# A change to a kernel

A Trainium2 kernel in raw Bass. Each change is traced through the code before it is run; then its result is given, and at the end why.

## The inputs

From the reference program:

~~~python
D_MODEL = 1024
BATCH = 1
SEQ = 256
DEPTH = 1
GRID_W = 64
CTX_LEN = 256
MLA_HEADS = 8
MLA_Q_RANK = 256
MLA_KV_RANK = 256
MLA_NOPE = 64
MLA_ROPE = 32
MLA_V = 64
MLA_SCALE = (MLA_NOPE + MLA_ROPE) ** -0.5
Q_BLOCK = 128
RET_HEADS = 4
RET_DK = 128
RET_DV = 128
RET_CHUNK = 128
D_FF = 2816
CONV_WIDTH = 3
ROPE_BASE = 10000.0
EPS = 1e-6
MLA_WIDTH = MLA_HEADS * MLA_V
RET_WIDTH = RET_HEADS * RET_DV
MIX_WIDTH = MLA_WIDTH + RET_WIDTH
IN_SIZES = (MLA_Q_RANK, MLA_KV_RANK, MLA_ROPE, RET_HEADS * RET_DK, RET_HEADS * RET_DK, RET_WIDTH, RET_WIDTH)
IN_SPLITS = tuple(int(v) for v in np.cumsum(IN_SIZES)[:-1])
IN_COLS = int(sum(IN_SIZES))
CHUNK = 64
D_MIX = D_MODEL
SWA_HEAD_DIM = 64
SWA_HEADS = (D_MIX // 2) // SWA_HEAD_DIM
SWA_KV_HEADS = 2
SWA_WIDTH = SWA_HEADS * SWA_HEAD_DIM
SWA_KV_WIDTH = SWA_KV_HEADS * SWA_HEAD_DIM
WINDOW = 128
WINDOW_CHUNKS = WINDOW // CHUNK
HGRN_HEAD_DIM = 128
HGRN_WIDTH = D_MIX - SWA_WIDTH
D_IN = sum(IN_SIZES_2)
MEM_LEN = 256
def setup_inputs(seed=0):
    out = dict(first_inputs(seed))
    for name, value in second_inputs(seed + 1).items():
        if name != "x":
            out[name + "_2"] = value
    return out
def setup_inputs(seed=0):
    import zlib
    import numpy as np
    out = dict(_drawn_inputs(seed))
    spreads = {}
    factors = {'g_norm1': 7.161,
     'g_q': 8.0,
     'g_kv': 8.0,
     'g_ret': 8.0,
     'g_norm2': 6.408,
     'conv_b': 6.005,
     'sinks_2': 64.0,
     'hgrn_lb_2': 5.966}
    for name, (base, spread) in spreads.items():
        noise = np.random.default_rng([zlib.crc32(name.encode()), seed]).standard_normal(out[name].shape)
        drawn = base * np.exp(spread * noise) if base else spread * noise
        out[name] = __import__('jax').numpy.asarray(drawn.astype(out[name].dtype))
    for name, factor in factors.items():
        out[name] = (out[name] * factor).astype(out[name].dtype)
    return out
~~~

## The kernel

This version passes the check below. Parts that the changes do not touch are left out, as marked.

~~~python
import math
from contextlib import ExitStack
import concourse.bass as bass
import numpy as np
from concourse import mybir
F32 = mybir.dt.float32
F32R = mybir.dt.float32r
U32 = mybir.dt.uint32
ALU = mybir.AluOpType
ACT = mybir.ActivationFunctionType
AX_X = mybir.AxisListType.X
P = 128
D = 1024
KD = D // P
T = 2
# ... lines 16 to 20 left out
MLA_H, NOPE, ROPE = 8, 64, 32
DQ = NOPE + ROPE
MLA_SCALE = DQ ** -0.5
# ... lines 24 to 33 left out
UNIT = 1024
NRAW = 6
NSPLIT = 3
C_ID = 0
# ... lines 38 to 49 left out
C_SWA = C_E1
# ... lines 51 to 53 left out
def constants():
# ... lines 55 to 81 left out
    for t in range(T):
# ... lines 83 to 85 left out
        at = C_SWA + t * P
# ... lines 87 to 168 left out
for _name, _, _n in NORMS:
# ... lines 170 to 175 left out
SLOT = {name: n for n, name in enumerate(SLOT_NAMES)}
POW_COLS = {**{f"{name}{t}": 1 for name in ("mixpost", "xpost", "ffnpost") for t in range(T)}, "ret": 8, "hgrn": 8, "final": 4}
ROUNDS = ([("mla", t, h) for t in range(T) for h in range(MLA_H)]
# ... lines 179 to 187 left out
GAIN_OF = {"mem": "g_mem_2", "cq": "g_q", "ckv": "g_kv", "ckvc": "g_kv", "mix": "g_mix_pre_2",
# ... lines 189 to 196 left out
PROBS = {"mla": 2, "swa": 4, "x": 4}
LATE_FIRST = {"wout0": (4, 6, 0, 2)}
PAIRS_FIRST = {"o": (2, 3, 0, 1)}
def copied_by_dve(kind, n):
    return kind != "mla" and n % 2 == 1
# ... lines 202 to 209 stand in the diff
    return (kind, t, h // per), h % per, h % per == per - 1
def build(nc, a, const, out):
    panels = plan_panels(a)
    units, units_of, summed = [], {name: [] for name, *_ in panels}, []
    def add_unit(name, k0, nk, cols, sources, kind):
        units_of[name].append(len(units))
        units.append((name, k0, nk, cols, sources))
        summed.append(kind == "sum")
    sums = [(name, k0, nk, cols, sources, kind) for p in SUMMED for name, kind, kt, nk, cols, sources in panels
            if name == f"ada{p}" for k0 in range(0, kt, nk)]
    for name, kind, kt, nk, cols, sources in panels:
        if kind == "sum":
            continue
        for other, n in EARLIER.get(name, ()):
            _, kind_, _, nk_, cols_, sources_ = next(x for x in panels if x[0] == other)
            add_unit(other, n * nk_, nk_, cols_, sources_, kind_)
        for n, k0 in enumerate(LATE_FIRST.get(name, range(0, kt, nk))):
            if any((name, n) in early for early in EARLIER.values()):
                continue
            add_unit(name, k0, nk, cols, sources, kind)
            for _ in range(SUMS_BESIDE.get((name, n), 0)):
                add_unit(*sums.pop(0))
    assert not sums
    last_unit = {name: us[-1] for name, us in units_of.items()}
# ... lines 234 to 239 stand in the diff
        n = sum(x < u for x in split_units) + NSPLIT - 1 - held
        return split_units[min(n, len(split_units) - 1)] + 1
    with ExitStack() as ctx:
        base = (nc.sbuf_base + 63) // 64 * 64
        at = [base]
        top = [0]
        def sb(name, shape, dt=F32):
            nbytes = (int(np.prod(shape[1:])) * 4 + 31) // 32 * 32
            t = nc.alloc_sbuf_tensor_at(name, shape, dt, offset=at[0])
            at[0] += nbytes
            top[0] = max(top[0], at[0])
            return t
        raw = [sb(f"raw{i}", [P, UNIT]) for i in range(NRAW)]
        w_hi = [sb(f"w_hi{i}", [P, UNIT], F32R) for i in range(NSPLIT)]
        w_lo = [sb(f"w_lo{i}", [P, UNIT], F32R) for i in range(NSPLIT)]
        res = sb("res", [P, T, D])
        row = sb("row", [P, T, D])
        h_at = at[0]
        hT_hi = sb("hT_hi", [P, KD, TOK], F32R)
        hT_lo = sb("hT_lo", [P, KD, TOK], F32R)
# ... lines 260 to 264 left out
        ident = k0[:, C_ID:C_ID + P]
# ... lines 266 to 289 left out
        at[0] = prob_at
        rstate = sb("rstate", [P, 2, 512])
        rtmp = sb("rtmp", [P, 2, 512])
        at[0] = epoch
# ... lines 294 to 296 left out
        at[0] = c_parts_at
# ... lines 298 to 314 left out
        at[0] = shared
# ... lines 316 to 321 left out
        at[0] = after_hc
# ... lines 323 to 328 left out
        at[0] = after_hc
# ... lines 330 to 333 left out
        at[0] = after_rows
# ... lines 335 to 339 left out
        at[0] = decay_at
        kT1 = sb("kT1", [P, MLA_H // 2, 2 * TOK])
        assert at[0] <= after_ret
        at[0] = after_ret
# ... lines 344 to 347 left out
        at[0] = h_at
# ... lines 349 to 351 left out
        at[0] = h_at
        kT0 = sb("kT0", [P, MLA_H // 2, 2 * TOK])
        kT = (kT0, kT1)
        at[0] = epoch + 4 * (C_END - C_E1 + 3 * D)
# ... lines 356 to 362 left out
        at[0] = epoch
# ... lines 364 to 372 left out
        qs_at = at[0]
# ... lines 374 to 385 left out
        end = at[0]
        at[0] = qs_at
        sxqT = sb("sxqT", [P, KD, TOK])
        at[0] = qs_at
        mix_row = sb("mix_row", [P, T, D])
# ... lines 391 to 397 stand in the diff
            return ctx.enter_context(nc.semaphore(name))
        raw_landed = [sem(f"raw_landed{i}") for i in range(NRAW)]
        w_hi_ready = sem("w_hi_ready")
        unit_ready = sem("unit_ready")
        w_used = sem("w_used")
# ... lines 403 to 431 left out
        ssq_ready = sem("ssq_ready")
        var_ready = sem("var_ready")
        rstd_ready = sem("rstd_ready")
# ... lines 435 to 440 stand in the diff
        decay_exp_ready = sem("decay_exp_ready")
        xi_ready = sem("xi_ready")
        qx_ready = sem("qx_ready")
# ... lines 444 to 449 left out
        res_ready = sem("res_ready")
# ... lines 451 to 466 left out
        def ready(eng, name):
            b, n = place[name]
            eng.wait_ge(filled[b], n + 1)
        def emptied(eng, name):
            b, n = place[name]
            eng.wait_ge(freed[b], n + 1)
        def ps(name):
            return bank[place[name][0]]
        def free(ins, name):
            ins.then_inc(freed[place[name][0]], 1)
        def vec(name, k=None):
            g, c, n = VEC[name]
            return vcol[g][:, c:c + n] if k is None else vcol[g][:, c + k:c + k + 1]
        def multiplied(eng, i):
            group, _, last = group_of(ROUNDS[i])
            if last:
                ready(eng, ("o",) + group)
            else:
                eng.wait_ge(pv_done, sum(not group_of(r)[2] for r in ROUNDS[:i + 1]))
# ... lines 486 to 495 left out
        def unit_view(t, u):
            _, _, nk, cols, _ = units[u]
            return t[:, 0:nk * cols]
# ... lines 499 to 503 left out
        def released(eng, u):
            if u in ends:
                ready(eng, ("end", units[u][0]))
            else:
                eng.wait_ge(w_used, inner[u])
# ... lines 509 to 558 left out
        RES = {"wout": 4, "down": 8, "final": 10, "mixpost": 14, "xpost": 18, "ffnpost": 22}
# ... lines 560 to 570 left out
        def _(pe):
            def claim(name, b):
                if uses[b]:
                    pe.wait_ge(freed[b], uses[b])
                place[name] = (b, uses[b])
                uses[b] += 1
                return bank[b]
            def fill(ins, name):
                ins.then_inc(filled[place[name][0]], 1)
            small = [0]
            def next_small():
                small[0] += 1
                return 4 + small[0] % 4
            side = [0]
            def next_side():
                side[0] ^= 1
                return 2 * side[0]
            def three(o, xh, xl, yh, yl, first, last, skip=False):
                pe.matmul(o, xh, yh, start=first, stop=False, skip_group_check=skip)
# ... lines 590 to 614 stand in the diff
                                               v == u and kk == nk - 1)
                                if v == u:
                                    fill(ins, use)
                                elif use == outs[-1]:
                                    ins.then_inc(w_used, 1)
                        yield
                        continue
                    first_k = units[u][1]
                    pe.wait_ge(unit_ready, u + 1)
                    hi, lo = halves_of_unit(u, nk)
                    final = u == last_unit[name]
                    begin = u == first_unit[name]
# ... lines 627 to 632 stand in the diff
                        if final:
                            fill(ins, use)
                    if not final:
                        ins.then_inc(w_used, 1)
                    yield
# ... lines 638 to 644 stand in the diff
                elif b is None:
                    b = next_side()
                for t in range(T):
                    outs.append((name, t))
                    claim(outs[-1], b + t)
                if ctxT is not None:
                    side[0] = 1
                    for t in range(T):
                        outs.append((name, T + t))
                        claim(outs[-1], b + 2 + t)
                def step(k, use, hi, lo, first, last):
                    t = use[1]
# ... lines 657 to 663 stand in the diff
                run(cols_steps(*args))
            def cols_steps(name, xh, xl, before=None):
                outs = [(name, 0), (name, 1)]
                b = next_side()
                for j in range(2):
                    claim(outs[j], b + j)
                def step(k, use, hi, lo, first, last):
                    for n in range(2):
                        c = (2 * use[1] + n) * P
                        o = ps(use)[:, n * TOK:(n + 1) * TOK]
                        f = first and n == 0
                        pe.matmul(o, hi[:, c:c + P], xh[:, k, :], start=f, stop=False, skip_group_check=True)
                        pe.matmul(o, hi[:, c:c + P], xl[:, k, :], start=False, stop=False, skip_group_check=True)
                        ins = pe.matmul(o, lo[:, c:c + P], xh[:, k, :], start=False, stop=last,
                                        skip_group_check=True)
                    return ins
                yield from panel(name, outs, step, before)
            def turn(name, wait_src=None, pairs=None, banks=None):
                src = turn_src(name)
                kt = next(x[1] for x in TURNS if x[0] == name)
                if name in UNSCALED:
                    pass
                elif wait_src is None:
                    rows_scaled(pe, name)
                else:
                    wait_src()
                if name in UNSCALED:
                    ps_ = list(pairs or range(kt // 2))
                    for p in ps_:
                        claim(("turn", name, p), banks[p % 2] if banks else next_small())
                    for t in range(T):
                        if t:
                            keep_busy(ps(("turn", name, ps_[0]))[:, P:2 * P], BUSY.get(name, 0))
                        for p in ps_:
                            pe.wait_ge(res_ready, RES[BEFORE[name]] - 2 * T + 2 * t + p // 2 + 1)
                            o = ps(("turn", name, p))
                            for kk in range(2):
                                c = (kk * T + t) * P
                                ins = pe.transpose(o[:, c:c + P], src(t, 2 * p + kk), ident)
                            if t == T - 1:
                                fill(ins, ("turn", name, p))
                    return
                for p in pairs or range(kt // 2):
                    use = ("turn", name, p)
                    o = claim(use, banks[p % 2] if banks else next_small())
                    for kk in range(2):
                        for t in range(T):
                            c = (kk * T + t) * P
                            ins = pe.transpose(o[:, c:c + P], src(t, 2 * p + kk), ident)
                    fill(ins, use)
            def turn_before(name):
                done = set()
                def before(k):
                    if k // 2 not in done:
                        done.add(k // 2)
                        turned(pe, name, k // 2)
                return before
# ... lines 721 to 735 left out
                def step(k, use, hi, lo, first, last):
                    pe.matmul(ps(use)[:, :], c_parts[:, k, :], hi, start=first, stop=False)
                    return pe.matmul(ps(use)[:, :], c_parts[:, k, :], lo, start=False, stop=last)
# ... lines 739 to 741 left out
            def sum_spread(p, b=None):
# ... lines 743 to 745 left out
                pe.wait_ge(unit_ready, last_unit[f"ada{p}"] + 1)
# ... lines 747 to 897 left out
            def attend(kind, work=(), between=None):
                rounds = [r for r in ROUNDS if r[0] == kind]
                start = ROUND[rounds[0]]
                def score(r):
                    i = ROUND[r]
                    _, t, h = r
# ... lines 904 to 936 left out
                def times_values(r):
                    i = ROUND[r]
                    _, t, h = r
# ... lines 940 to 945 left out
                    nk = key_tiles(kind, t)
# ... lines 947 to 980 left out
            def mixed(kind, sem_):
                for t in range(T):
                    emptied(pe, ("o", kind, t, 0))
                if sem_ is not None:
# ... lines 985 to 994 left out
            def ffn(up, down, pre, gen):
                run(cols_steps(f"{up}0", hT_hi, hT_lo, turn_before(pre)))
                for p in range(1, NFF):
                    cols_panel(f"{up}{p}", hT_hi, hT_lo)
                def before(k):
                    if k % 2 == 0:
                        pe.wait_ge(act_lo_ready, NFF * gen + k // 2 + 1)
                for p in range(2):
                    steps = rows_steps(f"{down}{p}", act_hi, act_lo, None if p else before)
                    for _ in range(8):
# ... lines 1005 to 1011 stand in the diff
                    for t in range(T):
                        emptied(pe, (f"gu{p}", t))
                    for kk in range(2):
                        for t in range(T):
# ... lines 1016 to 1024 stand in the diff
                        turn_product(p - 1)
                    run(steps)
                def before(k):
                    if k % 2 == 0:
                        emptied(pe, ("product", k // 2))
                steps = rows_steps("dn0", act_hi, act_lo, before)
                next(steps)
                next(steps)
                turn_product(NFF - 1)
                run(steps)
                rows_panel("dn1", act_hi, act_lo)
# ... lines 1036 to 1054 left out
            def step(k, use, hi, lo, first, last):
                c = slice(use[1] * P, (use[1] + 1) * P)
                o = ps(use)[:, 0:TOK]
                pe.matmul(o, hi[:, c], hT_hi[:, k, :], start=first, stop=False)
                pe.matmul(o, hi[:, c], hT_lo[:, k, :], start=False, stop=False)
                return pe.matmul(o, lo[:, c], hT_hi[:, k, :], start=False, stop=last)
# ... lines 1061 to 1181 left out
            def x_work():
                for n in range(6):
                    yield
                turn("xo", lambda: crossed(0), range(2), (0, 3))
                yield
                next(wo0)
# ... lines 1188 to 1194 stand in the diff
            next(wo1)
# ... lines 1196 to 1202 stand in the diff
            sp.dma_start(ident, const[:, C_ID:C_ID + P]).then_inc(in_ident, 16)
            for u, (name, k0, nk, cols, sources) in enumerate(units):
                slot = u % NRAW
                if u >= NRAW:
                    sp.wait_ge(unit_ready, u - NRAW + 1)
                dst = unit_view(raw[slot], u).rearrange("p (k n) -> p k n", k=nk)
                for c0, width, matrix, m0 in sources:
                    src = matrix[k0 * P:(k0 + nk) * P, m0:m0 + width].rearrange("(k p) n -> p k n", p=P)
                    sp.dma_start(dst[:, :, c0:c0 + width], src).then_inc(raw_landed[slot], 16)
# ... lines 1212 to 1219 left out
                for t in range(T):
                    if u == (2, 3)[t]:
                        sp.dma_start(res[:, t, :], a["x"][t * P:(t + 1) * P, :]).then_inc(in_x[t], 16)
                if u == first_unit["rq"]:
                    sp.dma_start(in_ctx[:, :, :], a["ctx"].rearrange("(t p) d -> p t d", p=P)).then_inc(in_ctxx, 16)
                if u == last_unit["qa"]:
                    sp.wait_ge(res_ready, RES["down"])
# ... lines 1227 to 1235 left out
            for p in range(2):
                sp.wait_ge(res_ready, RES["ffnpost"] - 2 * T + 3 * p + 1)
                sp.dma_start(out[0, P * p:P * p + P, 512 * p:512 * p + 512],
                             res[:, p, 512 * p:512 * p + 512]).then_inc(stored, 16)
            sp.wait_ge(stored, 16 * 2 * T)
        @block.gpsimd
        def _(pool):
# ... lines 1243 to 1251 left out
        def _(act):
            steps = [0]
            def step(ins):
                steps[0] += 1
                ins.then_inc(act_step, 1)
            def settle():
                act.wait_ge(act_step, steps[0])
            fed = [0]
            def feed(name, held=0):
                feed_units(reach(last_unit[name] + 1 if name else 0, held))
            def feed_units(stop):
                while fed[0] < min(stop, len(units)):
                    u = fed[0]
                    fed[0] += 1
                    if summed[u]:
# ... lines 1267 to 1275 stand in the diff
                while summed[n]:
                    n += 1
                feed_units(n + 1 if stop is None else min(n + 1, stop))
            for name, _ in VEC_GROUPS[0]:
# ... lines 1280 to 1291 left out
            def scale_row(name, src, dst):
                act.wait_ge(rstd_ready, POW[name] + 1)
                act.activation(dst, src, ACT.Copy, scale=rstd[:, SLOT[name], 1:2]).then_inc(row_ready_act, 1)
            def turn(name, after=None, pairs=None):
                kt = next(x[1] for x in TURNS if x[0] == name)
                hi, _, c = turn_dst(name)
                limit = reach(last_unit[after] + 1, 1) if after else 0
                if name in GAIN_OF:
                    emptied(act, ("vec", VEC[GAIN_OF[name]][0]))
                for p in pairs or range(kt // 2):
                    if p != 1:
                        feed_one(limit)
                    use = ("turn", name, p)
                    dst = hi[:, 2 * p:2 * p + 2, c:c + TOK]
                    if name in SHIFTED:
                        emptied(act, use)
                        act.activation(dst, fbuf[:, p % 2, :, :], ACT.Copy).then_inc(turn_hi, 1)
                        continue
                    ready(act, use)
                    if name in GAIN_OF:
                        act.activation(hi[:, 2 * p, c:c + TOK], ps(use)[:, 0:TOK], ACT.Copy,
                                       scale=vec(GAIN_OF[name], 2 * p))
                        act.activation(hi[:, 2 * p + 1, c:c + TOK], ps(use)[:, TOK:2 * TOK], ACT.Copy,
                                       scale=vec(GAIN_OF[name], 2 * p + 1)).then_inc(turn_hi, 1)
                    else:
                        act.activation(dst, ps(use)[:, :].rearrange("p (k t) -> p k t", k=2),
                                       ACT.Copy).then_inc(turn_hi, 1)
            def full(name, p):
# ... lines 1320 to 1322 left out
                before = turn_lo_at[name, p] - 2
                if before > 0:
                    act.wait_ge(turn_lo, before)
                for kk in range(2):
                    gain, shift = gain_shift(name, 2 * p + kk)
                    ins = act.activation(fbuf[:, p % 2, kk, :], ps(use)[:, kk * TOK:(kk + 1) * TOK], ACT.Identity,
                                         scale=gain, bias=shift)
# ... lines 1330 to 1334 left out
            act.activation(csilu[:, 0, :], vec("c"), ACT.Silu).then_inc(csilu_ready, 1)
            act.activation(csilu[:, 1, :], vec("c_ctx"), ACT.Silu).then_inc(csilu_ready, 1)
            act.wait_ge(csilu_ready, 2)
            for i in range(2):
                act.activation(c_parts[:, :, 64 * i:64 * i + 32],
                               csilu[:, i, :].unsqueeze(2).broadcast_to([P, KD, 32]), ACT.Copy).then_inc(c_hi_ready, 1)
# ... lines 1341 to 1413 left out
            for d in range(2):
                for h in range(RH):
                    act.activation(wctx[:, d, h, :], k1[:, C_WEXP - C_RCOS + 2 * d:C_WEXP - C_RCOS + 2 * d + 2],
                                   ACT.Exp, scale=lgam[:, 4 * d + h:4 * d + h + 1]).then_inc(wctx_ready, 1)
# ... lines 1418 to 1432 left out
            for h in range(RH):
                for d in range(2):
                    c = (C_XF, C_XB)[d] - C_RCOS
                    act.activation(xi[d][:, h, :], k1[:, c:c + TOK], ACT.Exp,
                                   scale=lgam[:, 4 * d + h:4 * d + h + 1]).then_inc(xi_ready, 1)
# ... lines 1438 to 1491 left out
            def attend(kind, events={}):
                scale = {"mla": MLA_SCALE, "swa": 1.0, "x": None}[kind]
# ... lines 1494 to 1496 left out
                def exponentials(r):
                    i = ROUND[r]
                    _, t, h = r
# ... lines 1500 to 1502 left out
                    before = i - PROBS[kind]
# ... lines 1504 to 1507 left out
                    ins = act.activation(prob_of(i)[:, 0:n], src, ACT.Exp, bias=nmax[:, i, 1:2],
                                         scale=xscale[:, 0, t:t + 1] if kind == "x" else scale,
# ... lines 1510 to 1539 left out
            def square_gated(panel_name, name, extra=False):
                for p in range(2):
# ... lines 1542 to 1547 left out
                    for t in range(T):
# ... lines 1549 to 1551 left out
                        act.wait_ge(res_ready, RES[panel_name] - 2 * T + T * p + t + 1)
# ... lines 1553 to 1564 left out
            for p in range(NFF):
# ... lines 1566 to 1568 left out
                for s in range(2):
# ... lines 1570 to 1573 left out
                    for j in range(2):
                        ch = KF * s + 2 * p + j
                        act.activation(conv[:, p % 2, s, j, :], ps(use)[:, j * TOK:(j + 1) * TOK], ACT.Identity,
                                       scale=vec("conv_w1", ch), bias=vec("conv_b", ch)).then_inc(conv_ready, 1)
# ... lines 1578 to 1583 left out
                act.activation(act_hi[:, 2 * p:2 * p + 2, :], prod[:, p % 2, :, :], ACT.Copy).then_inc(act_hi_ready, 1)
# ... lines 1585 to 1587 left out
            act.activation(mix_row[:, 1, :], row[:, 1, :], ACT.Copy, scale=rs12[:, 1:2]).then_inc(row_ready_act, 1)
            turn("mix", "wk1")
            act.wait_ge(res_ready, RES["down"])
# ... lines 1591 to 1626 left out
            act.activation(e_b[:, :, :], bmid[:, :, :], ACT.Exp, scale=-1.0).then_inc(hexp_ready, 1)
# ... lines 1628 to 1656 left out
            attend("swa", {1: [decay_last], 2: [decay_first], 3: [lambda: copy_row("ih", hi_row)],
                           6: [copy_kz], 7: [lambda: copy_row("gh", hg)], 13: [lambda: squares_of(0)],
                           15: [open_gate, lambda: squares_of(1), lambda: copy_row("wv0", Vx[:, :, 0:512])]})
            turn("o2", None, range(2))
# ... lines 1661 to 1670 stand in the diff
                for t in range(T):
                    act.wait_ge(res_ready, RES[after] - 2 * T + 2 * (t + 1))
                    square(name, 0, t, res[:, t, :])
            square_out("wout2_", "mixpost")
            feed_units(last_unit["wv1"] + 1)
# ... lines 1676 to 1686 left out
            act.wait_ge(xscale_ready, 2)
            attend("x", {3: [lambda: prepare("wo0", 1)], 4: [lambda: prepare("wo0", 2)],
                         7: [lambda: turn("xo", None, range(2))]})
# ... lines 1690 to 1697 stand in the diff
                ready(act, use)
                act.activation(act_hi[:, 2 * p:2 * p + 2, :], ps(use)[:, :].rearrange("p (k t) -> p k t", k=2),
                               ACT.Copy).then_inc(act_hi_ready, 1)
            act.wait_ge(rstd_ready, POW["ffnpre"] + 1)
            for p in range(NFF):
                feed_units(last_unit[f"gu{p}"] + 1)
# ... lines 1704 to 1706 left out
                for t in range(T):
# ... lines 1708 to 1710 left out
                    act.activation(sg[:, p % 2, t, :], ps((f"gu{p}", t))[:, 0:TOK], ACT.Silu,
                                   scale=rstd[:, SLOT["ffnpre"], t:t + 1]).then_inc(sg_ready, 1)
# ... lines 1713 to 1715 left out
            for p in range(2):
                act.wait_ge(res_ready, RES["ffnpost"] - 2 * T + p + 2)
                act.dma_start(out[0, P * p:P * p + P, 512 * (1 - p):512 * (1 - p) + 512],
                              res[:, p, 512 * (1 - p):512 * (1 - p) + 512]).then_inc(stored, 16)
        @block.vector
        def _(dve):
            steps = [0]
            def step(ins):
                steps[0] += 1
                ins.then_inc(dve_step, 1)
            def settle():
                dve.wait_ge(dve_step, steps[0])
# ... lines 1728 to 1730 left out
            def accumulate(u, ks=None):
                name, k0, nk, cols, _ = units[u]
                chunk = int(name[3:])
                acc = sum_of(chunk)
                dve.wait_ge(raw_landed[u % NRAW], landed[u])
                for k in ks or range(k0, k0 + nk):
# ... lines 1737 to 1751 left out
                    else:
                        ins.then_inc(unit_ready, 1)
            def feed_units(stop):
                while fed[0] < min(stop, len(units)):
                    u = fed[0]
                    fed[0] += 1
                    if summed[u]:
                        if units[u][1]:
                            dve.wait_ge(unit_ready, u)
                        k0, nk = units[u][1:3]
                        accumulate(u, range(k0 + 1, k0 + nk) if units[u - 1][0].startswith("down") else None)
                        continue
                    if units[u][0].startswith("down") and u + 1 < len(units) and summed[u + 1]:
                        if units[u + 1][1]:
                            dve.wait_ge(unit_ready, u)
# ... lines 1767 to 1774 stand in the diff
                dve.wait_ge(ssq_ready, c + T * parts)
                if parts == 1:
                    dve.tensor_scalar(var[:, n, 0:T], ssq[:, c:c + T], 1.0 / w, EPS, ALU.mult,
# ... lines 1778 to 1796 left out
            def turn(name, after=None, pairs=None, events={}):
                kt = next(x[1] for x in TURNS if x[0] == name)
                hi, lo, c = turn_dst(name)
                scaled = name in SHIFTED
                limit = reach(last_unit[after] + 1, 1) if after else 0
                def full(p):
                    use = ("turn", name, p)
                    ready(dve, use)
                    before = turn_lo_at[name, p] - 2 if p >= 2 else turn_lo_at[name, 0] - 1
                    if before:
                        dve.wait_ge(turn_lo, before)
# ... lines 1808 to 1814 left out
                def rest(p):
# ... lines 1816 to 1818 left out
                    if scaled:
                        dve.tensor_tensor(l, fbuf[:, p % 2, :, :], h.bitcast(F32), ALU.subtract).then_inc(turn_lo, 1)
# ... lines 1821 to 1844 left out
                free(dve.tensor_copy(vcol[g][:, :], ps(("vec", g))[:, 0:n]), ("vec", g))
# ... lines 1846 to 1848 left out
            for i in range(2):
                dve.tensor_tensor(c_parts[:, :, 64 * i + 32:64 * i + 64],
                                  csilu[:, i, :].unsqueeze(2).broadcast_to([P, KD, 32]),
                                  c_parts[:, :, 64 * i:64 * i + 32].bitcast(F32), ALU.subtract).then_inc(c_lo_ready, 1)
            feed(None)
            def spread(p):
# ... lines 1855 to 1931 left out
            for i in range(2):
                dve.tensor_tensor(lbc[:, 1 + i, :], lb[:, i * HH:(i + 1) * HH], lbc[:, 0, :],
                                  ALU.subtract).then_inc(lb_in_ready, 1)
# ... lines 1935 to 2077 left out
            def attend(kind, events={}, ahead={}):
# ... lines 2079 to 2081 left out
                def maxima(r):
                    i = ROUND[r]
                    _, t, h = r
# ... lines 2085 to 2132 left out
            def divide(r):
                kind, t, _ = r
                group, n, _ = group_of(r)
# ... lines 2136 to 2158 left out
            def gated(name, g):
                for p in range(2):
                    feed(f"{name}{p}", p)
                    for t in range(T):
# ... lines 2163 to 2173 left out
                        dve.tensor_tensor(res[:, t, c], res[:, t, c], o, ALU.add).then_inc(res_ready, 1)
                        if name == "down":
                            dve.wait_ge(res_ready, RES["down"] - 2 * T + T * p + t + 1)
                            dve.tensor_tensor(row[:, t, c], res[:, t, c], g_final[:, c], ALU.mult).then_inc(xg_ready, 1)
                            if p == 0:
                                feed_units(fed[0] + 1)
            def prenorm(name, after, ahead=None):
# ... lines 2181 to 2183 left out
                dve.wait_ge(res_ready, RES[after])
# ... lines 2185 to 2194 left out
            for p in range(NFF):
# ... lines 2196 to 2223 left out
                dve.tensor_tensor(act_lo[:, 2 * p:2 * p + 2, :], prod[:, p % 2, :, :],
                                  act_hi[:, 2 * p:2 * p + 2, :].bitcast(F32), ALU.subtract).then_inc(act_lo_ready, 1)
# ... lines 2226 to 2237 left out
            for t in range(T):
                dve.tensor_scalar(res[:, t, :], row[:, t, :], rstd[:, SLOT["final"], t:t + 1], None,
                                  ALU.mult).then_inc(res_ready, 1)
# ... lines 2241 to 2263 left out
            dve.tensor_tensor(by_chunk(bmid), by_chunk(cum), at_position(CH // 2 - 1), ALU.subtract).then_inc(cum_ready, 1)
            feed_units(first_unit["kva"] + 1)
            dve.tensor_tensor(by_chunk(logf), at_position(CH - 1), by_chunk(cum), ALU.subtract).then_inc(cum_ready, 1)
# ... lines 2267 to 2335 left out
            settle()
            for t in range(T):
                emptied(dve, ("ho", t))
# ... lines 2339 to 2344 stand in the diff
                    c = slice(512 * p, 512 * p + 512)
# ... lines 2346 to 2363 stand in the diff
                        emptied(dve, (f"{panel_name}{p}", t))
                        dve.scalar_tensor_tensor(res[:, t, half], row[:, t, half], rstd[:, r, t:t + 1],
                                                 res[:, t, half], ALU.mult, ALU.add).then_inc(res_ready, 1)
                        if name == "mixpost" and t == T - 1 and p == 0:
                            feed_units(last_unit["wv1"] + 1)
            postnorm("mixpost", "wout2_", 0)
            turn("xpre", "wv1")
            feed("wv1")
            copy_row("wv1", Vx[:, :, 512:])
# ... lines 2373 to 2378 left out
            feed("wq1", 1)
            attend("x", {3: [lambda: prepare("wo0", 1)], 4: [lambda: prepare("wo0", 2)],
                         7: [lambda: turn("xo", None, range(2))]})
# ... lines 2382 to 2389 stand in the diff
                use = ("product", p)
                dve.wait_ge(act_hi_ready, NFF + p + 1)
                free(dve.tensor_tensor(act_lo[:, 2 * p:2 * p + 2, :],
                                       ps(use)[:, :].rearrange("p (k t) -> p k t", k=2),
                                       act_hi[:, 2 * p:2 * p + 2, :].bitcast(F32), ALU.subtract), use)
            for p in range(NFF):
                feed_units(last_unit[f"gu{p}"] + 1)
# ... lines 2397 to 2402 left out
                    free(dve.scalar_tensor_tensor(prod_row(p, t), ps(use)[:, TOK:], rstd[:, SLOT["ffnpre"], t:t + 1],
                                                  sg[:, p % 2, t, :], ALU.mult, ALU.mult), use)
# ... lines 2405 to 2425 left out
~~~

## The check

Each version is built for the chip and then run in the instruction-level simulator with its race detector on. The run must end, and the outputs must be finite and agree with the reference within bounds. A version can fail by a data race, a semaphore race, a deadlock, NaN or inf, wrong values, a read of memory that it has not written, or a refusal by the build. The simulator fills memory that was never written with NaN and refuses most reads of bytes that still belong to an earlier tile.

## Change 1, to the kernel above

~~~diff
--- before.py
+++ after.py
@@ -202,8 +202,11 @@
 SWA_DENSE = (0, 1, 2, 3, 4, 5, 6, 9, 11, 13, 15)
 def swa_units(n):
     return LEAD["swa"] + sum(r < n for r in SWA_DENSE)
-BUSY = {"start": 17, "spread": 8,  "ffnpre": 14, "gu0": 8}
-BY_ROW_TILE = ("wout2_1", "wo1", "dn1")
+BUSY = {"start": 17, "spread": 8, }
+BY_ROW_TILE = {"wout2_1": 2, "wo1": 3, "dn1": 2}
+HEAD = 3
+FRONT_HI = [(t, k) for t in range(T) for k in range(KD)]
+FRONT_LO = ([(0, k) for k in range(6)] + [(1, k) for k in range(6)] + [(0, 6), (0, 7), (1, 6), (1, 7)])
 def group_of(r):
     kind, t, h = r
     per = 2 if kind == "x" else 8
@@ -234,6 +237,11 @@
     first_unit = {name: us[0] for name, us in units_of.items()}
     split_units = [u for u in range(len(units)) if not summed[u]]
     split_of = {u: n for n, u in enumerate(split_units)}
+    apart = units_of["gu0"][:HEAD]
+    ring = [u for u in split_units if u not in apart]
+    slot_of = {u: n % NSPLIT for n, u in enumerate(ring)}
+    slot_of.update({u: NSPLIT + n for n, u in enumerate(apart)})
+    slot_before = {u: ring[n - NSPLIT] for n, u in enumerate(ring) if n >= NSPLIT}
     ends = set(last_unit.values())
     inner = np.cumsum([u not in ends and not summed[u] for u in range(len(units))]).tolist()
     def reach(u, held=0):
@@ -391,7 +399,12 @@
         at[0] = end
         Vx = sb("Vx", [P, T, D])
         assert at[0] >= ffn_end
+        kx_at = at[0]
         KxT = sb("KxT", [P, KD, TOK])
+        for where in (qs_at, end, kx_at):
+            at[0] = where
+            w_hi.append(sb(f"w_hi{len(w_hi)}", [P, UNIT], F32R))
+            w_lo.append(sb(f"w_lo{len(w_lo)}", [P, UNIT], F32R))
         assert top[0] <= nc.sbuf_usable_end, (top[0], nc.sbuf_usable_end)
         bank = [ctx.enter_context(nc.psum_tensor(f"bank{i}", [P, 512], F32)) for i in range(8)]
         def sem(name):
@@ -435,6 +448,8 @@
         row_ready = sem("row_ready")
         turn_hi = sem("turn_hi")
         turn_lo = sem("turn_lo")
+        front_hi = sem("front_hi")
+        front_lo = sem("front_lo")
         ret_row_ready = sem("ret_row_ready")
         wctx_ready = sem("wctx_ready")
         decay_ready = sem("decay_ready")
@@ -590,25 +605,52 @@
                 pe.matmul(o, xh, yl, start=False, stop=False, skip_group_check=skip)
                 return pe.matmul(o, xl, yh, start=False, stop=last, skip_group_check=skip)
             def halves_of_unit(u, nk):
-                slot = split_of[u] % NSPLIT
+                slot = slot_of[u]
                 return (unit_view(w_hi[slot], u).rearrange("p (k n) -> p k n", k=nk),
                         unit_view(w_lo[slot], u).rearrange("p (k n) -> p k n", k=nk))
             def keep_busy(o, n):
                 for _ in range(n):
                     pe.transpose(o, ident, ident)
-            def panel(name, outs, step, before=None):
+            def front_ready(t, k):
+                if k % 4 == 3:
+                    emptied(pe, ("front", t, k // 4))
+                else:
+                    n = FRONT_LO.index((t, k)) + 1
+                    pe.wait_ge(front_lo, sum(x % 4 != 3 for _, x in FRONT_LO[:n]))
+            def panel(name, outs, step, before=None, between=None):
                 _, kind, kt, nk, cols, _ = next(x for x in panels if x[0] == name)
                 place[("end", name)] = place[outs[-1]]
                 keep_busy(ps(outs[0])[:, 0:P], BUSY.get(name, 0))
-                tail = units_of[name][-2:] if name in BY_ROW_TILE else []
+                tail = units_of[name][-BY_ROW_TILE[name]:] if name in BY_ROW_TILE else []
+                head = units_of[name][:HEAD] if name == "gu0" else []
                 for u in units_of[name]:
-                    if tail and u == tail[0]:
+                    if u in head[:-1]:
                         continue
-                    if tail and u == tail[1]:
-                        for v in tail:
-                            pe.wait_ge(unit_ready, v + 1)
+                    if head and u == head[-1]:
+                        for use in outs:
+                            for v in head:
+                                if use == outs[0]:
+                                    pe.wait_ge(unit_ready, v + 1)
+                                hi, lo = halves_of_unit(v, nk)
+                                for kk in range(nk):
+                                    k = units[v][1] + kk
+                                    front_ready(use[1], k)
+                                    ins = step(k, use, hi[:, kk, :], lo[:, kk, :], k == 0, False)
+                                if use == outs[-1]:
+                                    ins.then_inc(w_used, 1)
+                                else:
+                                    between(v)
+                        yield
+                        continue
+                    if u in tail[:-1]:
+                        continue
+                    if tail and u == tail[-1]:
                         for use in outs:
                             for v in tail:
+                                if use == outs[0]:
+                                    pe.wait_ge(unit_ready, v + 1)
+                                elif v == u and between is not None:
+                                    between(v)
                                 hi, lo = halves_of_unit(v, nk)
                                 for kk in range(nk):
                                     ins = step(units[v][1] + kk, use, hi[:, kk, :], lo[:, kk, :], False,
@@ -627,6 +669,8 @@
                     for use in outs:
                         for kk in range(nk):
                             k = first_k + kk
+                            if name == "gu0":
+                                front_ready(use[1], k)
                             if before is not None:
                                 before(k)
                             ins = step(k, use, hi[:, kk, :], lo[:, kk, :], begin and kk == 0, final and kk == nk - 1)
@@ -638,7 +682,7 @@
             def run(steps):
                 for _ in steps:
                     pass
-            def rows_steps(name, xh, xl, before=None, ctxT=None, b=None):
+            def rows_steps(name, xh, xl, before=None, ctxT=None, b=None, between=None):
                 outs = []
                 if ctxT is not None:
                     b = 0 if b is None else b
@@ -657,7 +701,7 @@
                     sh, sl = (xh, xl) if t < T else ctxT
                     s = slice((t % T) * P, (t % T + 1) * P)
                     return three(ps(use)[:, 0:hi.shape[1]], sh[:, k, s], sl[:, k, s], hi, lo, first, last)
-                yield from panel(name, outs, step, before)
+                yield from panel(name, outs, step, before, between)
             def rows_panel(*args, **kwargs):
                 run(rows_steps(*args, **kwargs))
             def cols_panel(*args):
@@ -1005,7 +1049,15 @@
                         next(steps)
                     sum_spread(10 + p)
                     run(steps)
-            def gated_rows(pre):
+            def turn_front(t, half):
+                use = ("front", t, half)
+                o = claim(use, next_small())
+                pe.wait_ge(res_ready, RES["xpost"] - 2 * T + 2 * t + half + 1)
+                for j in range(4):
+                    k = 4 * half + j
+                    ins = pe.transpose(o[:, j * P:(j + 1) * P], res[:, t, k * P:(k + 1) * P], ident)
+                fill(ins, use)
+            def gated_rows():
                 def turn_product(p):
                     use = ("product", p)
                     o = claim(use, next_small())
@@ -1016,9 +1068,13 @@
                             c = (kk * T + t) * P
                             ins = pe.transpose(o[:, c:c + P], prod_row(p, t)[:, kk * P:(kk + 1) * P], ident)
                     fill(ins, use)
-                turn(pre)
+                turn_front(0, 1)
+                def second_tile(u):
+                    n = apart.index(u)
+                    if n:
+                        turn_front(1, n - 1)
                 for p in range(NFF):
-                    steps = rows_steps(f"gu{p}", hT_hi, hT_lo, None if p else turn_before(pre))
+                    steps = rows_steps(f"gu{p}", hT_hi, hT_lo, between=None if p else second_tile)
                     next(steps)
                     next(steps)
                     if p:
@@ -1188,7 +1244,7 @@
                 yield
             xo_before = turn_before("xo")
             wo0 = rows_steps("wo0", hT_hi, hT_lo, xo_before, b=2)
-            wo1 = rows_steps("wo1", hT_hi, hT_lo, xo_before, b=0)
+            wo1 = rows_steps("wo1", hT_hi, hT_lo, xo_before, b=0, between=lambda u: turn_front(0, 0))
             attend("x", x_work())
             next(wo0)
             turn("xo", lambda: crossed(1), range(2, 4), (4, 5))
@@ -1196,7 +1252,7 @@
             run(wo0)
             run(wo1)
             side[0] = 1
-            gated_rows("ffnpre")
+            gated_rows()
         @block.sync
         def _(sp):
             count = [0] * NRAW
@@ -1267,9 +1323,11 @@
                         continue
                     n = split_of[u]
                     act.wait_ge(raw_landed[u % NRAW], landed[u])
-                    if n >= NSPLIT:
-                        released(act, split_units[n - NSPLIT])
-                    act.activation(unit_view(w_hi[n % NSPLIT], u), unit_view(raw[u % NRAW], u),
+                    if u in apart:
+                        ready(act, ("o",) + group_of(ROUNDS[-1])[0])
+                    elif u in slot_before:
+                        released(act, slot_before[u])
+                    act.activation(unit_view(w_hi[slot_of[u]], u), unit_view(raw[u % NRAW], u),
                                    ACT.Copy).then_inc(w_hi_ready, 1)
             def feed_one(stop=None):
                 n = fed[0]
@@ -1661,10 +1719,19 @@
             act.wait_ge(hsq_ready, T * HH)
             prepare("wout2_0", 3)
             turn("o2", None, range(2, 4))
+            def front(t, ks):
+                for k in ks:
+                    ready(act, ("front", t, k // 4))
+                    act.activation(hT_hi[:, k, t * P:(t + 1) * P], ps(("front", t, k // 4))[:, k % 4 * P:(k % 4 + 1) * P],
+                                   ACT.Copy, scale=vec(GAIN_OF["ffnpre"], k)).then_inc(front_hi, 1)
             def square_out(panel_name, name):
                 for p in range(2):
                     feed(f"{panel_name}{p}", 2 * p)
+                    if name == "xpost":
+                        feed_units(apart[-1] + 1 if p else last_unit["wo1"] + 1)
                     for t in range(T):
+                        if name == "xpost" and p and t:
+                            front(0, range(4))
                         ready(act, (f"{panel_name}{p}", t))
                         square(name, p, t, ps((f"{panel_name}{p}", t))[:, :])
             def square_res(name, after):
@@ -1690,8 +1757,9 @@
             prepare("wo0", 3)
             turn("xo", None, range(2, 4))
             square_out("wo", "xpost")
-            turn("ffnpre")
-            feed_units(first_unit["gu0"] + NSPLIT)
+            front(0, range(4, KD))
+            front(1, range(KD))
+            feed_units(last_unit["gu0"] + 1)
             square_res("ffnpre", "xpost")
             def round_product(p):
                 use = ("product", p)
@@ -1767,8 +1835,8 @@
                         accumulate(u + 1, range(units[u + 1][1], units[u + 1][1] + 1))
                     n = split_of[u]
                     dve.wait_ge(w_hi_ready, n + 1)
-                    dve.tensor_tensor(unit_view(w_lo[n % NSPLIT], u), unit_view(raw[u % NRAW], u),
-                                      unit_view(w_hi[n % NSPLIT], u).bitcast(F32), ALU.subtract).then_inc(unit_ready, 1)
+                    dve.tensor_tensor(unit_view(w_lo[slot_of[u]], u), unit_view(raw[u % NRAW], u),
+                                      unit_view(w_hi[slot_of[u]], u).bitcast(F32), ALU.subtract).then_inc(unit_ready, 1)
             def variance(name):
                 c, w, parts = SUMS_BEFORE[name], WIDTH[name], PARTS[name]
                 n = SLOT[name]
@@ -2339,6 +2407,18 @@
                 dve.tensor_tensor(row[:, t, 512:], row[:, t, 512:], hg[:, t, :], ALU.mult).then_inc(hgrn_out_ready, 1)
             prepare("wout2_0", 3)
             turn("o2", None, range(2, 4))
+            def front(pieces):
+                for t, k in pieces:
+                    use = ("front", t, k // 4)
+                    dve.wait_ge(front_hi, FRONT_HI.index((t, k)) + 1)
+                    h = slice(t * P, (t + 1) * P)
+                    ins = dve.scalar_tensor_tensor(hT_lo[:, k, h], ps(use)[:, k % 4 * P:(k % 4 + 1) * P],
+                                                   vec(GAIN_OF["ffnpre"], k), hT_hi[:, k, h].bitcast(F32),
+                                                   ALU.mult, ALU.subtract)
+                    if k % 4 == 3:
+                        free(ins, use)
+                    else:
+                        ins.then_inc(front_lo, 1)
             def postnorm(name, panel_name, n):
                 def times_gain(p, t, n=n):
                     use = (f"{panel_name}{p}", t)
@@ -2346,18 +2426,26 @@
                     dve.wait_ge(ssq_ready, SUMS_BEFORE[name] + T * p + t + 1)
                     free(dve.tensor_tensor(row[:, t, c], ps(use)[:, :], g_post[:, n, c], ALU.mult), use)
                 feed(f"{panel_name}0")
+                if name == "xpost":
+                    feed_units(last_unit["wo1"] + 1)
                 c = SUMS_BEFORE[name]
                 for t in range(T):
                     times_gain(0, t)
                 step(dve.tensor_scalar(sums[:, 0:T], ssq[:, c:c + T], 1.0 / D, EPS, ALU.mult, ALU.add))
                 feed(f"{panel_name}1", 2)
+                if name == "xpost":
+                    feed_units(apart[-1] + 1)
                 for t in range(T):
                     r, n = SLOT[f"{name}0"], POW[f"{name}{t}"]
+                    if name == "xpost" and t:
+                        front(FRONT_LO[:4])
                     dve.wait_ge(ssq_ready, c + T + t + 1)
                     settle()
                     dve.scalar_tensor_tensor(var[:, r, t:t + 1], ssq[:, c + T + t:c + T + t + 1], 1.0 / D, sums[:, t:t + 1],
                                              ALU.mult, ALU.add).then_inc(var_ready, 1)
                     times_gain(1, t)
+                    if name == "xpost" and t:
+                        front(FRONT_LO[4:6])
                     dve.wait_ge(rstd_ready, n + 1)
                     for p in range(2):
                         half = slice(512 * p, 512 * p + 512)
@@ -2382,8 +2470,8 @@
             prepare("wo0", 3)
             turn("xo", None, range(2, 4))
             postnorm("xpost", "wo", 1)
-            turn("ffnpre")
-            feed_units(first_unit["gu0"] + NSPLIT)
+            front(FRONT_LO[6:])
+            feed_units(last_unit["gu0"] + 1)
             variance("ffnpre")
             dve.wait_ge(rstd_ready, POW["ffnpre"] + 1)
             def rest_of_product(p):
~~~

### Trace

1. Hunks in order.
- Constants: `BUSY` loses "ffnpre" and "gu0"; `BY_ROW_TILE` gives tail lengths (wo1 now 3); `HEAD = 3`, `FRONT_HI`, `FRONT_LO`.
- Slots: `apart` is the first three gu0 units, slots 3, 4, 5; the others keep the ring of `NSPLIT`, with `slot_before`.
- SBUF: three `w_hi`/`w_lo` pairs placed at `qs_at`, `end` (Vx) and `kx_at` (KxT).
- Semaphores `front_hi`, `front_lo`.
- PE `panel`: head branch for gu0, `front_ready`, `between`, unit waits moved into the tail loop.
- PE `turn_front(t, half)`: four transposes of `res` into a `next_small()` bank; `turn(pre)` removed.
- `wo1` gets `between=turn_front(0, 0)`.
- ACT feed: `slot_of`, apart units wait on the last "o" group; ACT `front` writes `hT_hi`.
- DVE feed writes `w_lo[slot_of[u]]`; DVE `front` writes `hT_lo` and frees the bank.

2. Space. Each pair is 2 × 4096 = 8192 bytes per partition. `sxqT`/`mix_row` at `qs_at`, `Vx` [P,2,1024] and `KxT` [P,8,256] are each 8192 bytes, taking TOK = T·P = 256 from `n * TOK` filling a 512-column bank twice. The pairs overlay them exactly and `top` does not grow.

3. Aliased bytes. Can ACT overwrite Vx, KxT or sxqT while PE still reads them? The write follows `ready(act, ("o",) + group_of(ROUNDS[-1])[0])`, filled by the last values matmul of the "x" attention. The Trainium skill, page "TensorE: Matmul & The Clock Gate", states that matmuls start and end in program order, so the earlier scores and values matmuls are done. DVE's `w_lo` write follows through `w_hi_ready`. `mix_row` was used at the earlier "mix" turn. Whether ROUNDS ends with "x" is in lines left out; `attend("x", ...)` is the last attend printed.

4. Semaphore `front_lo`. DVE increments it for pieces with k % 4 != 3, in FRONT_LO order: (0,0..2) give 1..3, (0,4),(0,5) 4..5, (1,0..2) 6..8, (1,4),(1,5) 9..10, (0,6) 11, (1,6) 12. `front_ready` computes the same prefix sums, for example (1,0): n = 7, five earlier plus one = 6. For k = 3 or 7 PE waits `emptied(pe, ("front", t, k // 4))`; the freeing pieces (0,3), (1,3), (0,7), (1,7) are each the last DVE piece of their bank. One engine increments, counts match.

5. Semaphore `front_hi`. ACT order: `front(0, range(4))`, `front(0, range(4, KD))`, `front(1, range(KD))`, equal to FRONT_HI, so DVE's `FRONT_HI.index((t, k)) + 1` names the right piece.

6. Cycles, first tile. PE in the wo1 tail fills (wo1,0), runs two units for (wo1,1), then `between` calls `turn_front(0, 0)`, waiting `res_ready` ≥ 18 − 4 + 0 + 0 + 1 = 15, the t=0, p=0 add in `postnorm`. That needs ACT's square of (wo1,0), which comes before `front(0, range(4))`. Before it ACT feeds up to `apart[-1] + 1`; apart units wait only on raw and the "o" group. The wo1 tail holds three ring slots at once, equal to NSPLIT. DVE feeds all of wo1 before `times_gain(0, t)`; those units need `released` of wo0 units, which PE gives in `run(wo0)`. DVE then runs `front(FRONT_LO[:4])` at t=1, needing ACT pieces that need only the turn. No cycle here.

7. Cycles, second tile. `turn_front(0, 1)` waits 16, already passed. DVE's `front(FRONT_LO[4:6])` needs `front_hi` 5 and 6, given by ACT after square(1,1). In the head with nk = 1024/512 = 2, units cover k 0-1, 2-3, 4-5. For outs[0], `between(v)` turns (1,0) after unit 1 and (1,1) after unit 2, waiting 17 and 18, which DVE reaches without PE. For outs[1], (1,0..5) come from `front(FRONT_LO[6:])`. The fourth gu0 unit is a ring unit fed after `front(1, ...)`, with `slot_before` a wo1 unit already released. It needs (0,6), (0,7), (1,6), (1,7), which DVE does before its feed. `w_used` gets three increments from the head, as `inner` counts, and `next(steps)` twice covers the head and the last unit. The chain ends.

8. `hT` overwrite against wo1. wo1 reads `hT_hi/lo[:, k, s]` for tile t. ACT's first `front` writes `hT_hi[:, 0..3, 0:128]` while PE still runs the last wo1 unit for (wo1,1), which reads columns 128:256. The columns are disjoint. Tile-0 reads precede the transposes whose fill ACT waits on. Tile-1 writes wait on turns issued after all of wo1. Ordered.

9. PSUM bank of a front tile. Both ACT and DVE read `ps(("front", t, k // 4))`. Do they hit the bank together?
ACT: for k = 0..3, `ready(act, ...)` (already met after k = 0), then `act.activation(hT_hi[...], ps(...)[:, k % 4 * P:(k % 4 + 1) * P], ...).then_inc(front_hi, 1)`. Nothing holds k = 1 back after k = 0.
DVE: piece (0,0) waits `front_hi` ≥ 1 only, then `scalar_tensor_tensor` reads `ps(use)[:, 0:128]`.
So DVE reads columns 0:128 of the bank while ACT may read columns 128:256, 256:384, 384:512, on all 128 partitions. The Trainium skill, page "PSUM — Partial Sum Buffer", states that a ScalarE read with a VectorE read on one bank and quadrant collides, disjoint columns included, raising an error with wrong reads.
The old `turn` avoided this: its two activations on one bank increment `turn_hi` only on the second, so the DVE half started after ACT had left the bank. The new code increments per piece.
Is anything else ordering DVE after ACT's k = 3? DVE arrives at `front(FRONT_LO[:4])` after the t=0 adds, with no wait on `front_hi` 4 until piece (0,3). The `ssq_ready` wait for t=1, which would cover it, comes after the call. DVE may be idle there, waiting for the first piece, so it can start as ACT begins k = 1. The pair is unordered and can overlap in time.

10. The same pattern recurs. Bank (0,1): DVE (0,4) waits 5 while ACT reads k = 5, 6, 7. Banks (1,0) and (1,1): DVE (1,0) waits 9 while ACT reads k = 1..3.

11. Operands and values. The DVE op has one PSUM tensor input, an SBUF pointer scalar and an SBUF tensor, all starting at partition 0; legal. It forms psum·gain − hi, the low part. The fp32 transposes write whole 128-column blocks. The `GAIN_OF["ffnpre"]` columns come through `vec`, written long before. The `emptied(act, ("vec", ...))` wait leaves with `turn("ffnpre")`, but earlier turns such as "xpre" come first on ACT. Bank reuse is guarded by `claim` on `freed`, with one free per front tile.

12. Weighing. Counts, slots, aliasing and waits close. The one open finding is step 9: ACT and DVE reads of one front bank with no order between DVE piece k and ACT pieces k+1 onward, present on every schedule and first met at ("front", 0, 0). The doubt is whether the detector counts a read-against-read bank conflict. The forecast is a failure by PSUM bank conflict.

Verdict before the run: it fails with a data race (chance of passing: 40 in 100).

### Result

The version failed with a data race.

~~~text
PsumBankConflict: PSUM bank conflict (core 0): DVE READ(bank7) and the earlier Activation READ(bank7) both use PSUM bank 7, partitions 0-31, and nothing orders them: the earlier instruction is Activation instruction #558 and engine DVE is only synchronized with Activation instructions through #555.
Prior Instruction I-7748 : ACT Activation wait:S[filled7]>=28 out=[dt.float32r@hT_hi_63_set+768:[[2048, 128], [1, 128]]] in=[dt.float32@bank7_set+384:[[512, 128], [1, 128]], 0, dt.float32@vcol1_71_set+43:[[108, 128], [1, 1]], 0] func=ActivationFunctionType.Copy  update:S[front_hi]++1
Current Instruction I-9711 : DVE TensorScalarPtr wait:S[front_hi]>=1 out=[dt.float32r@hT_lo_64_set:[[2048, 128], [1, 128]]] in=[dt.float32@bank7_set:[[512, 128], [1, 128]], dt.float32@vcol1_71_set+40:[[108, 128], [1, 1]], dt.float32@hT_hi_63_set:[[2048, 128], [1, 128]]] op0=AluOpType.mult reverse0=False op1=AluOpType.subtract reverse1=False apply_transpose=False is_tensor_scalar_addr=False is_scalar_tensor_tensor=True is_tensor_tensor_scan=False negate_second_output=False  update:S[front_lo]++1
~~~

## Trying a fix

Step 9 found it. I-9711, DVE reading `bank7` on `front_hi>=1`, meets I-7748, ACT reading columns from 384 of it: Activation #558, k = 3, known only through #555. DVE must wait for each bank's fourth ACT piece, which also mends step 10's three banks.

~~~diff
--- before.py
+++ after.py
@@ -2411,5 +2411,5 @@
                 for t, k in pieces:
                     use = ("front", t, k // 4)
-                    dve.wait_ge(front_hi, FRONT_HI.index((t, k)) + 1)
+                    dve.wait_ge(front_hi, FRONT_HI.index((t, k // 4 * 4 + 3)) + 1)
                     h = slice(t * P, (t + 1) * P)
                     ins = dve.scalar_tensor_tensor(hT_lo[:, k, h], ps(use)[:, k % 4 * P:(k % 4 + 1) * P],
~~~

The waits become 4, 8, 12 and 16, so every DVE read of a front bank follows all four ACT reads. No cycle appears: each ACT group needs only its filled bank and earlier squares, and the PE turns need `res_ready` 15 to 18, which DVE reaches first. Counts and bytes stay unchanged. The remaining risk is a hidden fault in the overlaid weight slots or later waits, partly resting on left-out lines. Chance of passing: 84 in 100.

The patched version passed the check.

The check passed, so the waits of 4, 8, 12 and 16 order both engines' reads of every front bank; the patched version was not run on a chip. The patch cures the fault and gives up the overlap of DVE's early pieces with ACT's later ones on one bank. The forecast's "needs only its filled bank and earlier squares" is false: `square_out` also calls `feed_units`, which waits on `raw_landed`, on the last "o" bank for the `apart` units, and on `released` slots for ring units. These close no cycle.

## Why change 1 failed

The deciding rule is the bank rule of the Trainium skill, page "PSUM — Partial Sum Buffer": two engines must not touch one bank and quadrant together, read against read and disjoint columns included. The page reports an error status and mostly wrong reads, so a chip would show the fault wherever the two overlap. Before the change, `turn` incremented `turn_hi` once per bank, on the last activation that read it.

The trace in hindsight. Steps 9 and 10 decided it and hold. The result settles the doubt in step 12: the detector counts a read against a read. Step 7's "already passed" for the wait of 16 is not shown by the code, since PE has waited only for 15 by then; the add that makes 16 follows on DVE without PE, so no cycle comes of it. Step 7's "which DVE reaches without PE", of 17 and 18, is false: at t = 1 DVE first takes the pieces in `FRONT_LO[:6]`, which need PE's turns of (0, 0) and (0, 1), and the `ssq_ready` wait needs the square of (wo1, 1). PE issues all of these before it waits for 17, so again no cycle comes of it. Step 7 gave `front(FRONT_LO[4:6])` the waits 5 and 6; in the patched version both are 8, the end of ACT's pieces for that bank, whose turn needs only 16. Step 2 inferred TOK = 256, and the message's row of 2048 = 8·256 agrees. Step 3 rested on left-out lines for ROUNDS, step 7 guessed nk = 2, step 6 named only wo0 units as those that wo1's slots wait for, though `EARLIER`, and so the ring's order, is not printed, and step 11 assumed that "xpre" is in GAIN_OF; the patched version keeps those parts unchanged and passes.

To carry over. When two engines use one PSUM bank and a change splits the first engine's signal into one increment per column piece, check that each access of one engine is ordered before or after each access of the other in the same bank and quadrant, reads and disjoint columns included. A wait for the matching piece alone leaves the first engine's later pieces unordered; a wait for its last access to the bank is one way to order them.
